# Two-layer network: neighbourhood attention, long convolution and product-key expert lookup

A Trainium2 kernel in raw Bass, and a series of changes to it. Each change is traced through the code, then its result is given.

The kernel runs two layers, each with a modulation, a mixing stage (windowed attention with a gate in the first layer, a long convolution in a cosine and sine basis in the second), a residual norm and an expert lookup. In `experts`, Vector selects 32 expert slots per section, and Pool gathers their rows in groups of `RING` = 8 into `u_ring` and `v_ring`. Vector reduces each `u_ring` row to a dot product, Scalar applies Gelu and builds scaled identity matrices in the two halves of `diagonal`, and the matmuls add the weighted `v_ring` rows into PSUM. Semaphores with running counts order the engines: `dots_done` and `v_used`, primed by memsets in layer 0, give the ring slots back to Pool, while `u_landed`, `v_landed`, `weights_ready` and `diagonals_ready` pass data forward.

## The inputs

The reference program's inputs, by name, type and shape:

~~~text
x: float32 [1, 512, 1024]
c: float32 [1, 1024]
ctx: float32 [1, 256, 1024]
c_ctx: float32 [1024]
mod_w: float32 [2, 1024, 6144]
mod_b: float32 [2, 6144]
ln_g: float32 [2, 2, 1024]
ln_b: float32 [2, 2, 1024]
ab_w_in: float32 [1, 1024, 2560]
ab_w_out: float32 [1, 1024, 1024]
na_rpb: float32 [1, 8, 15, 31]
gm_w_s: float32 [1, 4, 128, 128]
gm_b_s: float32 [1, 4, 128]
hy_w_in: float32 [1, 1024, 3072]
hy_b_in: float32 [1, 3072]
hy_conv_w: float32 [1, 3, 3072]
hy_conv_b: float32 [1, 3072]
hy_ffn_w1: float32 [1, 33, 64]
hy_ffn_b1: float32 [1, 64]
hy_ffn_f1: float32 [1, 64]
hy_ffn_w2: float32 [1, 64, 64]
hy_ffn_b2: float32 [1, 64]
hy_ffn_f2: float32 [1, 64]
hy_ffn_w3: float32 [1, 64, 2048]
hy_d: float32 [1, 1024]
hy_w_out: float32 [1, 1024, 1024]
peer_wq: float32 [2, 1024, 2048]
peer_keys: float32 [2, 8, 2, 128, 128]
peer_u: float32 [2, 16384, 1024]
peer_v: float32 [2, 16384, 1024]
~~~

## The kernel

This version passes the check below. Parts that the changes do not touch are left out, as marked.

~~~python
from contextlib import ExitStack
from types import SimpleNamespace
import numpy as np
import concourse.bass as bass
from concourse import mybir
F32 = mybir.dt.float32
U32 = mybir.dt.uint32
ALU = mybir.AluOpType
ACT = mybir.ActivationFunctionType
AX_X = mybir.AxisListType.X
P = 128
D = 1024
SEQ = 512
CTX = 256
KT = D // P
TT = SEQ // P
CT = CTX // P
HALF = 512
ALPHA = 4 ** 0.25
EPS = 1e-5
HEADS = 8
HEAD_DIM = 64
GRID_W = 64
GRID_ROWS = SEQ // GRID_W
WIN_COLS = 16
NA_DIM = HEADS * HEAD_DIM
KEYS_ALL = SEQ + CTX
RPB_ROWS = 2 * 8 - 1
TAB = RPB_ROWS - 1
MASKED = -1e30
GROUPS = 4
PEER_HEADS = 8
NKEYS = 128
TOPK = 16
SLOTS = PEER_HEADS * TOPK
HP = 2 * PEER_HEADS
RING = 8
LOWEST = -3.4e38
NFFT = 2 * SEQ
EMB = 33
FFN = 64
MAGIC = 1.5 * 2 ** 23
TWO_PI_HIGH = 6.28125
TWO_PI_MID = float(np.floor((2 * np.pi - TWO_PI_HIGH) * 2 ** 21) / 2 ** 21)
TWO_PI_LOW = float(2 * np.pi - TWO_PI_HIGH - TWO_PI_MID)
PI_BELOW = float(np.nextafter(np.float32(np.pi), np.float32(0)))
class Chain:
    def __init__(self, semaphore):
        self.semaphore, self.count = semaphore, 0
    def mark(self, instruction):
        instruction.then_inc(self.semaphore, 1)
        self.count += 1
    def wait(self, engine):
        engine.wait_ge(self.semaphore, self.count)
    def link(self, engine, instruction):
        self.mark(instruction)
        self.wait(engine)
class SelectionChain(Chain):
    def __init__(self, semaphore):
        super().__init__(semaphore)
        self.each, self.before = None, 0
    def begin(self, nth):
        if self.each is None and self.count:
            self.each = self.count
        self.before = (nth - 1) * self.each if self.each else 0
        self.count = 0
    def wait(self, engine):
        engine.wait_ge(self.semaphore, self.before + self.count)
        engine.nop(nofuse=True)
def setup(nc, m, a):
    with ExitStack() as scope:
        cond = scope.enter_context(nc.sbuf_tensor("cond", [P, 2, KT], F32))
        cond_silu = scope.enter_context(nc.sbuf_tensor("cond_silu", [P, 2, KT], F32))
        block = scope.enter_context(nc.Block(no_gpsimd_drain=True))
        @block.sync
        def _(sp):
            sp.dma_start(cond[:, 0, :], a["c"].rearrange("a (p k) -> p (a k)", k=KT)).then_inc(m.setup_landed, 16)
            sp.dma_start(cond[:, 1, :], a["c_ctx"].rearrange("(p k) -> p k", k=KT)).then_inc(m.setup_landed, 16)
            sp.dma_start(m.ident[:], a["ident"]).then_inc(m.setup_landed, 16)
            sp.dma_start(m.ranks[:], a["ranks"]).then_inc(m.setup_landed, 16)
            sp.dma_start(m.x[:], a["x"][0].rearrange("(t p) d -> p t d", p=P)).then_inc(m.setup_landed, 16)
            sp.dma_start(m.xm[:, 0:CT, :], a["ctx"][0].rearrange("(t p) d -> p t d", p=P)).then_inc(m.setup_landed, 16)
        @block.scalar
        def _(act):
            act.wait_ge(m.setup_landed, 96)
            act.activation(cond_silu[:], cond[:], ACT.Silu).then_inc(m.silu_done, 1)
        @block.vector
        def _(dve):
            m.vector.mark(dve.memset(m.ones[:], 1.0))
            dve.wait_ge(m.silu_done, 1)
            m.vector.link(dve, dve.tensor_copy(m.cond_wide[:], cond_silu[:].unsqueeze(3).to_broadcast([P, 2, KT, P])))
def modulation(nc, m, a, layer):
# ... lines 93 to 99 left out
    with ExitStack() as scope:
        w = scope.enter_context(nc.sbuf_tensor(f"mod_w{layer}_sb", [P, ring, KT, HALF], F32))
        b = scope.enter_context(nc.sbuf_tensor(f"mod_b{layer}_sb", [1, ring, HALF], F32))
        block = scope.enter_context(nc.Block(no_gpsimd_drain=True))
        @block.sync
        def _(sp):
            for n in range(blocks):
                if n >= ring:
                    last = max(i for i, (block_n, _) in enumerate(products) if block_n == n - ring)
                    sp.wait_ge(m.mod_row_ready, done_before + last + 1)
                sp.dma_start(w[:, n % ring], weights[:, :, n * HALF:(n + 1) * HALF]).then_inc(m.mod_landed[n % ring], 16)
                sp.dma_start(b[:, n % ring], biases[:, n * HALF:(n + 1) * HALF]).then_inc(m.mod_landed[n % ring], 16)
# ... lines 112 to 123 left out
        def _(dve):
            for i, (n, who) in enumerate(products):
                dve.wait_ge(m.mod_row_ready, done_before + i + 1)
                is_scale = n * HALF // D in (1, 4)
                cols = slice(n * HALF, (n + 1) * HALF)
                out = m.mod[:, cols] if who == 0 else m.xm[:, 2:4, :].rearrange("p t d -> p (t d)")[:, cols]
                dve.tensor_scalar_add(out, m.psum[:, i % 4, :], 1.0 if is_scale else 0.0).then_inc(m.mod_row_taken, 1)
def project(nc, m, a):
# ... lines 132 to 135 left out
    with ExitStack() as scope:
        w = scope.enter_context(nc.sbuf_tensor("ab_w_sb", [P, 2, KT, HALF], F32))
        h = scope.enter_context(nc.sbuf_tensor("h_rows0", [P, 2, D], F32))
        block = scope.enter_context(nc.Block(no_gpsimd_drain=True))
        @block.sync
        def _(sp):
            for n in range(blocks):
                if n >= 2:
                    last = max(i for i, product in enumerate(products) if product[0] == n - 2)
                    sp.wait_ge(m.proj_ready, last + 1)
                sp.dma_start(w[:, n % 2], weights[:, :, n * HALF:(n + 1) * HALF]).then_inc(m.proj_landed[n % 2], 16)
        @block.vector
        def _(dve):
            modulate_rows_vector(m, dve, h, TT + CT)
# ... lines 150 to 209 left out
def transpose_tile_scalar(m, act, t, i):
    for half in range(2):
        n = 2 * i + half
        act.wait_ge(m.rows_transposed, m.turned_before + n + 1)
        bank = m.psum[:, 4 + n % 4, :].rearrange("p (k n) -> p k n", k=4)
        act.copy(m.cols[:, 4 * half:4 * half + 4, t * P:(t + 1) * P], bank).then_inc(m.columns_ready, 1)
def mix(nc, m, a):
    items = [(head, t) for head in range(HEADS) for t in range(TT)]
    with ExitStack() as scope:
        table = scope.enter_context(nc.sbuf_tensor("bias_table", [P, 2, TAB, GRID_W], F32))
        window = scope.enter_context(nc.sbuf_tensor("window", [P, GRID_W], F32))
        w_s = scope.enter_context(nc.sbuf_tensor("w_s_sb", [P, GROUPS, P], F32))
        b_s = scope.enter_context(nc.sbuf_tensor("b_s_sb", [P, GROUPS], F32))
        logits = scope.enter_context(nc.sbuf_tensor("logits", [P, 2, KEYS_ALL], F32))
        probs_t = scope.enter_context(nc.sbuf_tensor("probs_t", [P, 2, KEYS_ALL], F32))
        neg_max = scope.enter_context(nc.sbuf_tensor("neg_max", [P, 2], F32))
        row_sum = scope.enter_context(nc.sbuf_tensor("row_sum", [P, 2], F32))
        inv_sum = scope.enter_context(nc.sbuf_tensor("inv_sum", [P, 2], F32))
        stats = scope.enter_context(nc.sbuf_tensor("gv_stats", [P, TT, 6], F32))
        moments = scope.enter_context(nc.sbuf_tensor("gv_moments", [P, TT, 2], F32))
# ... lines 230 to 233 left out
        def _(sp):
# ... lines 235 to 237 left out
            for head in range(HEADS):
                if head >= 2:
                    sp.wait_ge(m.scores_biased, TT * (head - 1))
                for r2 in range(2):
                    source = a["rpb_shifted"][head, :, 1 - r2:1 - r2 + TAB, :]
                    sp.dma_start(table[r2 * GRID_W:(r2 + 1) * GRID_W, head % 2], source).then_inc(m.table_landed[head % 2], 16)
        @block.vector
        def _(dve):
# ... lines 246 to 258 left out
            def gate(t):
                dve.wait_ge(m.mixed_ready, t + 1)
                for g in range(GROUPS):
                    cols = slice(g * P, (g + 1) * P)
                    last = dve.scalar_tensor_tensor(m.xm[:, t, HALF + g * P:HALF + (g + 1) * P], m.psum[:, mixed_bank, cols],
                                                    b_s[:, g:g + 1], m.gate_rows[:, t, cols], ALU.add, ALU.mult)
                last.then_inc(m.mixed_taken, 1)
            def bias_scores(i):
                head, t = items[i]
                if t == 0:
                    dve.wait_ge(m.table_landed[head % 2], 32 * (head // 2 + 1))
                    mask = window[:].unsqueeze(1).to_broadcast([P, TAB, GRID_W])
                    m.vector.link(dve, dve.tensor_tensor(table[:, head % 2], table[:, head % 2], mask, ALU.add))
                dve.wait_ge(m.scores_ready, i + 1)
# ... lines 273 to 281 left out
            def take_turned(i):
                dve.wait_ge(m.probs_turned, 2 * i + 1)
                if i >= 2:
                    dve.wait_ge(m.heads_out_ready, i - 1)
                dve.tensor_copy(probs_t[:, i % 2, 0:HALF], m.psum[:, turn_bank[0], :]).then_inc(m.turned_taken_vector, 1)
                dve.wait_ge(m.probs_ready, i + 1)
                m.vector.mark(dve.reciprocal(inv_sum[:, i % 2:i % 2 + 1], row_sum[:, i % 2:i % 2 + 1]))
            def take_out(i):
                head, t = items[i]
                m.vector.wait(dve)
                dve.wait_ge(m.heads_out_ready, i + 1)
                dve.tensor_scalar(m.xm[:, t, head * HEAD_DIM:(head + 1) * HEAD_DIM],
                                  m.psum[:, out_bank, (i % 2) * HEAD_DIM:(i % 2 + 1) * HEAD_DIM],
                                  inv_sum[:, i % 2:i % 2 + 1], None, ALU.mult).then_inc(m.heads_out_taken, 1)
            bias_scores(0)
            for t in range(TT):
                gate(t)
            for i in range(len(items)):
                if i + 1 < len(items):
                    bias_scores(i + 1)
                take_turned(i)
                take_out(i)
        @block.scalar
        def _(act):
            act.wait_ge(m.gv_var_ready, 1)
            act.activation(moments[:, :, 1], moments[:, :, 1], ACT.Sqrt).then_inc(m.gv_std_ready, 1)
            def take_ctx(i):
                act.wait_ge(m.scores_ready, i + 1)
                if i >= 2:
                    act.wait_ge(m.probs_turned, 2 * (i - 1))
                act.copy(logits[:, i % 2, SEQ:KEYS_ALL], m.psum[:, ctx_bank[i % 2], 0:CTX]).then_inc(m.ctx_scores_taken, 1)
            def exponentials(i):
                act.wait_ge(m.max_ready, i + 1)
                if i >= 2:
                    act.wait_ge(m.heads_out_taken, i - 1)
                act.activation(logits[:, i % 2, :], logits[:, i % 2, :], ACT.Exp, bias=neg_max[:, i % 2:i % 2 + 1],
                               accum_out=row_sum[:, i % 2:i % 2 + 1]).then_inc(m.probs_ready, 1)
            def take_turned(i):
                act.wait_ge(m.probs_turned, 2 * i + 2)
                if i >= 2:
                    act.wait_ge(m.heads_out_ready, i - 1)
                act.copy(probs_t[:, i % 2, HALF:KEYS_ALL], m.psum[:, turn_bank[1], 0:CTX]).then_inc(m.turned_taken_scalar, 1)
            take_ctx(0)
            exponentials(0)
            for i in range(len(items)):
                if i + 1 < len(items):
                    take_ctx(i + 1)
                take_turned(i)
                if i + 1 < len(items):
                    exponentials(i + 1)
        def scores(pe, i):
            head, t = items[i]
            part = slice((head % 2) * HEAD_DIM, (head % 2 + 1) * HEAD_DIM)
            if i >= 2:
# ... lines 336 to 342 left out
        def _(pe):
            pe.wait_ge(m.mix_consts_landed, 48)
            for t in range(TT):
# ... lines 346 to 352 left out
                if t == 0:
                    scores(pe, 0)
            for i, (head, t) in enumerate(items):
                if i + 1 < len(items):
                    scores(pe, i + 1)
                pe.wait_ge(m.probs_ready, i + 1)
# ... lines 359 to 393 left out
def norm_tile_scalar(m, act, moments):
    m.roots += 1
    act.wait_ge(m.var_ready, m.roots)
    act.activation(moments[:, 1:2], moments[:, 1:2], ACT.Sqrt).then_inc(m.std_ready, 1)
def residual(nc, m, a, layer):
    weights = (a["ab_w_out"] if layer == 0 else a["hy_w_out"])[0].rearrange("(k p) n -> p k n", p=P)
    turned_first = TT if layer == 0 else 0
    with ExitStack() as scope:
        w = scope.enter_context(nc.sbuf_tensor(f"w_out{layer}", [P, 2, KT, HALF], F32))
        ln = scope.enter_context(nc.sbuf_tensor(f"ln_mix{layer}", [P, 2, D], F32))
        scratch = scope.enter_context(nc.sbuf_tensor(f"scratch_mix{layer}", [P, D], F32))
        stats = scope.enter_context(nc.sbuf_tensor(f"stats_mix{layer}", [P, 2, 6], F32))
        moments = scope.enter_context(nc.sbuf_tensor(f"moments_mix{layer}", [P, 2], F32))
        block = scope.enter_context(nc.Block(no_gpsimd_drain=True))
        @block.sync
        def _(sp):
            for half in range(2):
                sp.dma_start(w[:, half], weights[:, :, half * HALF:(half + 1) * HALF]).then_inc(m.out_landed, 16)
            sp.dma_start(ln[:, 0, :], a["ln_g"][layer, 0:1, :].to_broadcast([P, D])).then_inc(m.ln_landed, 16)
            sp.dma_start(ln[:, 1, :], a["ln_b"][layer, 0:1, :].to_broadcast([P, D])).then_inc(m.ln_landed, 16)
# ... lines 414 to 433 left out
        def _(dve):
            dve.wait_ge(m.ln_landed, 32 * (2 * layer + 1))
            for t in range(TT):
                dve.wait_ge(m.mix_out_ready, layer * TT + t + 1)
                m.vector.link(dve, norm_tile_vector(m, dve, t, m.mod[:, 2 * D:3 * D], ln, scratch,
                                                    (2 * (t % 2), 2 * (t % 2) + 1), moments, stats))
                m.vector.link(dve, dve.tensor_tensor(m.xm[:, t, :], m.x[:, t, :], m.mod[:, 4 * D:5 * D], ALU.mult))
                dve.tensor_tensor(m.xm[:, t, :], m.xm[:, t, :], m.mod[:, 3 * D:4 * D], ALU.add).then_inc(m.tile_modulated, 1)
        @block.scalar
        def _(act):
            for t in range(turned_first):
                transpose_tile_scalar(m, act, t, t)
            for t in range(TT):
                norm_tile_scalar(m, act, moments)
                transpose_tile_scalar(m, act, t, turned_first + t)
    m.turned_before += 2 * (turned_first + TT)
def score_keys(nc, m, a, layer):
    weights = a["peer_wq"][layer].rearrange("(k p) n -> p k n", p=P)
    blocks = HP * P // HALF
    with ExitStack() as scope:
        w = scope.enter_context(nc.sbuf_tensor(f"wq{layer}", [P, 2, KT, HALF], F32))
        keys = scope.enter_context(nc.sbuf_tensor(f"keys{layer}", [P, HP, NKEYS], F32))
        query = scope.enter_context(nc.sbuf_tensor(f"query{layer}", [P, 2, SEQ], F32))
# ... lines 457 to 459 left out
        def _(sp):
            for n in range(blocks):
                if n >= 2:
                    sp.wait_ge(m.query_ready, done + 4 * (n - 1))
                sp.dma_start(w[:, n % 2], weights[:, :, n * HALF:(n + 1) * HALF]).then_inc(m.wq_landed[n % 2], 16)
                if n == 0:
                    sp.dma_start(keys[:], a["peer_keys_t"][layer].rearrange("h d k -> d h k")).then_inc(m.keys_landed, 16)
# ... lines 467 to 490 left out
        def _(act):
            for i in range(HP):
                act.wait_ge(m.query_ready, done + i + 1)
                if i >= 2:
                    act.wait_ge(m.key_scores_ready, done + i - 1)
                act.copy(query[:, i % 2, :], m.psum[:, i % 2, :]).then_inc(m.query_taken, 1)
        @block.vector
        def _(dve):
            m.vector.mark(dve.memset(m.scores[:, TT * 4, :], 0.0))
            by_tile = m.scores[:, 0:TT * 4, :].rearrange("p (t q) (j k) -> p t q j k", t=TT, j=4)
            for i in range(HP):
                dve.wait_ge(m.key_scores_ready, done + i + 1)
                dve.tensor_copy(by_tile[:, :, i // 4, i % 4, :],
                                m.psum[:, 2 + i % 2, :].rearrange("p (t k) -> p t k", t=TT)).then_inc(m.key_scores_taken, 1)
def experts(nc, m, a, layer):
    sections = SLOTS // 32
    groups = 32 // RING
    u_table, v_table = a[f"peer_u{layer}"], a[f"peer_v{layer}"]
    with ExitStack() as scope:
        def sb(name, shape, dtype=F32):
            return scope.enter_context(nc.sbuf_tensor(f"{name}{layer}", shape, dtype))
        idx = sb("idx", [P, (4 * TT + 1) * 32], U32)
        gates = sb("gates", [P, (4 * TT + 1) * 32])
        u_more = sb("u_more", [P, 2, D])
        v_ring = sb("v_ring", [P, RING, D])
        current = sb("current", [P, 2, RING], U32)
        dots = sb("dots", [P, 2, RING])
        acted = sb("acted", [P, 2, RING])
        weights = sb("weights", [P, 2, RING])
        diagonal = sb("diagonal", [P, 2, RING, P])
        zeros = sb("zeros", [1, HALF])
        ln = sb("ln_peer", [P, 2, D])
# ... lines 523 to 535 left out
        digits_f = sb("digits_f", [P, 2, 2, TOPK])
        match = sb("match", [P, 2, TOPK, TOPK])
        found = sb("found", [P, 2, 2 * TOPK])
        expd = sb("expd", [P, 2, TOPK])
# ... lines 540 to 545 left out
        def select(dve, section, nth):
            def rounds(values, remaining, tops, ats, n):
                for i in range(n):
                    m.select.mark(dve.max(tops[:, i, 0:8], values[:, i, :]))
                m.select.wait(dve)
                for i in range(n):
                    m.select.mark(dve.max_index(ats[:, i, 0:8], tops[:, i, 0:8], values[:, i, :]))
                    m.select.mark(dve.match_replace(remaining[:, i, :], tops[:, i, 0:8], values[:, i, :], LOWEST))
                m.select.wait(dve)
                for i in range(n):
                    m.select.mark(dve.max(tops[:, i, 8:16], remaining[:, i, :]))
                m.select.wait(dve)
                for i in range(n):
                    m.select.mark(dve.max_index(ats[:, i, 8:16], tops[:, i, 8:16], remaining[:, i, :]))
                m.select.wait(dve)
            m.select.begin(nth)
            m.select.link(dve, dve.tensor_copy(first[:].rearrange("p j k -> p (j k)"), m.scores[:, bass.ds(section, 1), :].squeeze(1)))
            rounds(first, rest, top, top_at, 4)
            m.select.mark(dve.tensor_copy(top_at_f[:], top_at[:]))
            sets = top[:].rearrange("p (h s) r -> p h s r", s=2)
            sets_at = top_at_f[:].rearrange("p (h s) r -> p h s r", s=2)
            square = [P, 2, TOPK, TOPK]
            m.select.link(dve, dve.tensor_tensor(sums[:].rearrange("p h (r s) -> p h r s", r=TOPK),
                                                 sets[:, :, 0, :].unsqueeze(3).to_broadcast(square),
                                                 sets[:, :, 1, :].unsqueeze(2).to_broadcast(square), ALU.add))
            rounds(sums, sums_rest, best, best_at, 2)
            dve.tensor_tensor(expd[:], best[:], best[:, :, 0:1].to_broadcast([P, 2, TOPK]), ALU.subtract).then_inc(m.shifted_ready, 1)
            m.select.mark(dve.tensor_single_scalar(digits[:, 0], best_at[:], 4, ALU.logical_shift_right))
            m.select.mark(dve.tensor_single_scalar(digits[:, 1], best_at[:], TOPK - 1, ALU.bitwise_and))
            m.select.wait(dve)
            m.select.link(dve, dve.tensor_copy(digits_f[:], digits[:]))
            for s in range(2):
                ranks = m.ranks[:].unsqueeze(1).unsqueeze(1).to_broadcast(square)
                m.select.link(dve, dve.tensor_tensor(match[:], digits_f[:, s].unsqueeze(3).to_broadcast(square), ranks, ALU.is_equal))
                m.select.link(dve, dve.tensor_tensor(match[:], match[:], sets_at[:, :, s, :].unsqueeze(2).to_broadcast(square), ALU.mult))
                m.select.link(dve, dve.tensor_reduce(found[:, s, :], match[:].rearrange("p h r s -> p (h r) s"), AX_X, ALU.add))
            m.select.link(dve, dve.scalar_tensor_tensor(found[:, 0, :], found[:, 0, :], float(NKEYS), found[:, 1, :], ALU.mult, ALU.add))
            m.select.mark(dve.tensor_copy(idx[:, bass.ds(section * 32, 32)], found[:, 0, :]))
            dve.wait_ge(m.exps_ready, nth)
            m.select.link(dve, dve.tensor_reduce(denom[:], expd[:], AX_X, ALU.add))
            m.select.link(dve, dve.reciprocal(denom[:], denom[:]))
            dve.tensor_tensor(gates[:, bass.ds(section * 32, 32)].rearrange("p (h r) -> p h r", h=2), expd[:],
                              denom[:].unsqueeze(2).to_broadcast([P, 2, TOPK]), ALU.mult).then_inc(m.section_selected, 1)
        @block.sync
        def _(sp):
            sp.dma_start(ln[:, 0, :], a["ln_g"][layer, 1:2, :].to_broadcast([P, D])).then_inc(m.ln_landed, 16)
            sp.dma_start(ln[:, 1, :], a["ln_b"][layer, 1:2, :].to_broadcast([P, D])).then_inc(m.ln_landed, 16)
            if layer == 1:
                for t in range(TT):
                    sp.wait_ge(m.tile_done, TT + t + 1)
                    sp.dma_start(a["out"][0, t * P:(t + 1) * P, :], m.x[:, t, :]).then_inc(m.out_stored, 16)
                sp.wait_ge(m.out_stored, 16 * TT)
        @block.gpsimd
        def _(pool):
            with pool.Fori(0, TT * sections) as s:
                pool.wait_ge(m.section_selected, sections_before + s + 1)
                for g in range(groups):
                    group = groups_before + s * groups + g
                    pool.tensor_copy(current[:, g % 2, :], idx[:, bass.ds(s * 32 + g * RING, RING)]).then_inc(m.current_ready, 1)
                    pool.wait_ge(m.dots_done, group * RING + RING)
                    pool.wait_ge(m.current_ready, group + 1)
                    pool.nop(nofuse=True)
                    for j in range(RING):
                        pool.indirect_dma_start(out=u_ring[j], out_offset=None, in_=u_table,
                                                in_offset=bass.IndirectOffsetOnAxis(ap=current[:, g % 2, j:j + 1], axis=0)).then_inc(m.u_landed[j], 16)
                    pool.wait_ge(m.v_used, group * RING + RING)
                    pool.nop(nofuse=True)
                    for j in range(RING):
                        pool.indirect_dma_start(out=v_ring[:, j, :], out_offset=None, in_=v_table,
                                                in_offset=bass.IndirectOffsetOnAxis(ap=current[:, g % 2, j:j + 1], axis=0)).then_inc(m.v_landed[j], 16)
        def norm(dve, t):
            if t == 0:
                dve.wait_ge(m.ln_landed, 32 * (2 * layer + 2))
            dve.wait_ge(m.experts_ready, layer * TT + t + 1)
            norm_tile_vector(m, dve, t, m.mod[:, 5 * D:6 * D], ln, scratch, (2 * t, 2 * t + 1), moments, stats).then_inc(m.tile_done, 1)
        @block.vector
        def _(dve):
            m.vector.mark(dve.memset(zeros[:], 0.0))
            if layer == 0:
                dve.memset(found[:], 0.0).then_inc(m.dots_done, RING)
                dve.memset(match[:], 0.0).then_inc(m.v_used, RING)
            m.vector.wait(dve)
            dve.engine_nop().then_inc(m.zeros_ready, 1)
            select(dve, 0, sections_before + 1)
            for t in range(TT):
                with dve.Fori(0, sections) as q:
                    section = t * sections + q
                    select(dve, section + 1, sections_before + section + 2)
                    for g in range(groups):
                        group = groups_before + section * groups + g
                        for j in range(RING):
                            dve.wait_ge(m.u_landed[j], (group + 1) * 16)
                            dve.tensor_tensor_reduce(out=u_ring[j], in0=u_ring[j], in1=m.xm[:, t, :], scale=1.0, scalar=0.0,
                                                     op0=ALU.mult, op1=ALU.add, accum_out=dots[:, g % 2, j:j + 1]).then_inc(m.dots_done, 1)
                        dve.wait_ge(m.acted_ready, group + 1)
                        dve.tensor_tensor(weights[:, g % 2, :], acted[:, g % 2, :], gates[:, bass.ds(section * 32 + g * RING, RING)],
                                          ALU.mult).then_inc(m.weights_ready, 1)
                if t >= 1:
                    norm(dve, t - 1)
            norm(dve, TT - 1)
        @block.scalar
        def _(act):
            def exponentials(nth):
                act.wait_ge(m.shifted_ready, nth)
                act.activation(expd[:], expd[:], ACT.Exp).then_inc(m.exps_ready, 1)
            exponentials(sections_before + 1)
            for t in range(TT):
                with act.Fori(0, sections) as q:
                    exponentials(sections_before + t * sections + q + 2)
                    for g in range(groups):
                        group = groups_before + (t * sections + q) * groups + g
                        act.wait_ge(m.dots_done, (group + 2) * RING)
                        act.activation(acted[:, g % 2, :], dots[:, g % 2, :], ACT.Gelu).then_inc(m.acted_ready, 1)
                        act.wait_ge(m.weights_ready, group + 1)
                        act.wait_ge(m.v_used, group * RING)
                        for j in range(RING):
                            last = act.activation(diagonal[:, g % 2, j, :], m.ident[:], ACT.Copy, scale=weights[:, g % 2, j:j + 1])
                        last.then_inc(m.diagonals_ready, 1)
                if t >= 1:
                    norm_tile_scalar(m, act, moments)
            norm_tile_scalar(m, act, moments)
        @block.tensor
        def _(pe):
            pe.wait_ge(m.zeros_ready, layer + 1)
            for t in range(TT):
                for half in range(2):
                    pe.matmul(m.psum[:, 2 * t + half, :], zeros[:, 0:P], zeros[:], start=True, stop=False)
                with pe.Fori(0, sections) as q:
                    for g in range(groups):
                        group = groups_before + (t * sections + q) * groups + g
                        pe.wait_ge(m.diagonals_ready, group + 1)
                        for j in range(RING):
                            pe.wait_ge(m.v_landed[j], (group + 1) * 16)
                            for half in range(2):
                                mm = pe.matmul(m.psum[:, 2 * t + half, :], diagonal[:, g % 2, j, :],
                                               v_ring[:, j, half * HALF:(half + 1) * HALF], start=False, stop=False)
                            mm.then_inc(m.v_used, 1)
                for half in range(2):
                    mm = pe.matmul(m.psum[:, 2 * t + half, :], zeros[:, 0:P], zeros[:], start=False, stop=True)
                mm.then_inc(m.experts_ready, 1)
def sine_vector(m, dve, out, product, bias, freq, turns):
    m.vector.link(dve, dve.tensor_scalar(out, product, bias, freq, ALU.add, ALU.mult))
    m.vector.link(dve, dve.tensor_scalar(turns, out, 1 / (2 * np.pi), MAGIC, ALU.mult, ALU.add))
    m.vector.link(dve, dve.tensor_scalar_add(turns, turns, -MAGIC))
    for part in (TWO_PI_HIGH, TWO_PI_MID, TWO_PI_LOW):
        m.vector.link(dve, dve.scalar_tensor_tensor(out, turns, -part, out, ALU.mult, ALU.add))
    dve.tensor_scalar(out, out, PI_BELOW, -PI_BELOW, ALU.min, ALU.max).then_inc(m.angle_ready, 1)
def filter_spectrum(nc, m, a):
    with ExitStack() as scope:
        def sb(name, shape):
            return scope.enter_context(nc.sbuf_tensor(name, shape, F32))
        position = sb("position", [EMB, SEQ])
        w1, w2, w3 = sb("ffn_w1", [EMB, FFN]), sb("ffn_w2", [FFN, FFN]), sb("ffn_w3", [FFN, 2 * D])
        ffn = sb("ffn_vectors", [FFN, 4])
        hidden = sb("hidden", [FFN, 2, SEQ])
        turns = sb("turns", [FFN, SEQ])
        decay = sb("decay", [P, 2, D])
        fwd, bwd = sb("fwd", [P, TT, D]), sb("bwd", [P, TT, D])
# ... lines 704 to 802 left out
def hyena_project(nc, m, a):
    tiles = 3 * KT
    weights = a["hy_w_in"][0].rearrange("(k p) n -> p k n", p=P)
    with ExitStack() as scope:
        w = scope.enter_context(nc.sbuf_tensor("hy_w_sb", [P, 2, KT, HALF], F32))
        h = scope.enter_context(nc.sbuf_tensor("h_rows1", [P, 2, D], F32))
        z = scope.enter_context(nc.sbuf_tensor("z_padded", [P, 2, SEQ + 2], F32))
        conv = scope.enter_context(nc.sbuf_tensor("conv", [P, SEQ], F32))
        vectors = scope.enter_context(nc.sbuf_tensor("hy_vectors_sb", [P, 5, tiles], F32))
        block = scope.enter_context(nc.Block(no_gpsimd_drain=True))
        @block.sync
        def _(sp):
            sp.dma_start(vectors[:], a["hy_vectors"]).then_inc(m.hy_vectors_landed, 16)
            for n in range(tiles // 4):
                if n >= 2:
                    sp.wait_ge(m.z_ready, 4 * (n - 1))
                sp.dma_start(w[:, n % 2], weights[:, :, n * HALF:(n + 1) * HALF]).then_inc(m.hy_landed[n % 2], 16)
# ... lines 820 to 863 left out
def convolve(nc, m, a):
    with ExitStack() as scope:
        def sb(name, shape):
            return scope.enter_context(nc.sbuf_tensor(name, shape, F32))
# ... lines 868 to 875 left out
        def _(sp):
            sp.dma_start(skip[:], a["hy_d_t"]).then_inc(m.inverse_landed, 16)
            sp.dma_start(cos_out[:], a["cos_out"].rearrange("(f p) t -> p f t", p=P)).then_inc(m.inverse_landed, 16)
            sp.dma_start(sin_out[:], a["sin_out"].rearrange("(f p) t -> p f t", p=P)).then_inc(m.inverse_landed, 16)
# ... lines 880 to 909 left out
        def _(act):
            for i in range(2 * TT):
                act.wait_ge(m.v_turned, i + 1)
                act.copy(v_rows[:, i // 2, (i % 2) * HALF:(i % 2 + 1) * HALF], m.psum[:, 4 + i % 4, :]).then_inc(m.v_rows_taken, 1)
# ... lines 914 to 918 left out
            for i in range(8):
                ft, cols = i // 2, slice((i % 2) * HALF, (i % 2 + 1) * HALF)
                dve.wait_ge(m.v_spectrum_ready, i + 1)
                v_re, v_im = m.psum[:, 2 * (i % 2), :], m.psum[:, 2 * (i % 2) + 1, :]
                k_re, k_im = m.k_re[:, ft, cols], m.k_im[:, ft, cols]
                m.vector.mark(dve.tensor_tensor(parts[:, 0, :], v_re, k_re, ALU.mult))
                m.vector.mark(dve.tensor_tensor(parts[:, 1, :], v_im, k_im, ALU.mult))
                m.vector.mark(dve.tensor_tensor(parts[:, 2, :], v_re, k_im, ALU.mult))
                dve.tensor_tensor(parts[:, 3, :], v_im, k_re, ALU.mult).then_inc(m.spectra_used, 1)
                m.vector.wait(dve)
                dve.wait_ge(m.spectra_used, i + 1)
                sign = minus[:, 0:1] if ft == 0 else minus[:, 1:2]
                m.vector.mark(dve.scalar_tensor_tensor(k_re, parts[:, 1, :], sign, parts[:, 0, :], ALU.mult, ALU.add))
                m.vector.mark(dve.tensor_tensor(k_im, parts[:, 2, :], parts[:, 3, :], ALU.add))
                m.vector.wait(dve)
                if ft == 0:
                    m.vector.link(dve, dve.tensor_copy(m.k_im[0:1, 0, cols], parts[0:1, 1, :]))
                dve.engine_nop().then_inc(m.spectra_multiplied, 1)
            dve.wait_ge(m.inverse_landed, 48)
            for k in range(KT):
                dve.wait_ge(m.y_ready, k + 1)
                dve.scalar_tensor_tensor(mixed[:], m.v_cols[:, k, :], skip[:, k:k + 1], m.psum[:, 4 + k % 4, :],
                                         ALU.mult, ALU.add).then_inc(m.y_taken, 1)
                dve.wait_ge(m.y_taken, k + 1)
                m.vector.link(dve, dve.tensor_tensor(m.cols[:, k, 0:SEQ], mixed[:], m.x0[:, k, :], ALU.mult))
SEMAPHORES = """
setup_landed silu_done mod_row_ready mod_row_taken vector_steps selection_steps
proj_ready proj_taken rows_ready rows_transposed columns_ready
mix_consts_landed scores_biased gv_var_ready gv_std_ready gv_ready mixed_ready mixed_taken scores_ready
probs_turned ctx_scores_taken max_ready probs_ready turned_taken_vector turned_taken_scalar
heads_out_ready heads_out_taken var_ready std_ready out_landed ln_landed mix_out_ready tile_modulated
query_ready query_taken keys_landed key_scores_ready key_scores_taken
section_selected shifted_ready exps_ready current_ready dots_done v_used acted_ready weights_ready
diagonals_ready zeros_ready experts_ready tile_done out_stored
ffn_landed hidden_ready angle_ready sine_ready filter_ready filter_taken parts_final abs_ready abs_summed
parts_ready dft_landed spectrum_ready spectrum_taken highest_ready highest_taken
hy_vectors_landed z_ready z_taken pads_ready conv_done
inverse_landed v_turned v_rows_taken v_spectrum_ready spectra_used spectra_multiplied y_ready y_taken
""".split()
SLOT_SEMAPHORES = {"mod_landed": 3, "proj_landed": 2, "table_landed": 2, "wq_landed": 2, "decay_landed": 2,
                   "hy_landed": 2, "u_landed": RING, "v_landed": RING}
def program(nc, a):
    with ExitStack() as whole:
        handles = {name: whole.enter_context(nc.semaphore(name)) for name in SEMAPHORES}
        handles |= {name: [whole.enter_context(nc.semaphore(f"{name}{j}")) for j in range(n)]
                    for name, n in SLOT_SEMAPHORES.items()}
        m = SimpleNamespace(**handles)
        m.vector = Chain(m.vector_steps)
        m.select = SelectionChain(m.selection_steps)
        m.rows_before = m.turned_before = m.norms = m.roots = 0
        def sb(scope, name, shape):
            return scope.enter_context(nc.sbuf_tensor(name, shape, F32))
        m.psum = whole.enter_context(nc.psum_tensor("psum", [P, 8, HALF], F32))
        m.x = sb(whole, "x_rows", [P, TT, D])
        m.xm = sb(whole, "xm_rows", [P, TT, D])
        m.mod = sb(whole, "mod_rows", [P, 6 * D])
        m.cols = sb(whole, "cols", [P, KT, KEYS_ALL])
        m.ident = sb(whole, "ident_sb", [P, P])
        m.ones = sb(whole, "ones", [P, P])
        m.ranks = sb(whole, "ranks_sb", [P, TOPK])
        m.cond_wide = sb(whole, "cond_wide", [P, 2, KT, P])
        m.x0 = m.xm[:].rearrange("p t (a n) -> p (t a) n", n=SEQ)
        setup(nc, m, a)
        modulation(nc, m, a, 0)
        with ExitStack() as scope:
            m.q_cols = sb(scope, "q_cols", [P, 4, SEQ])
            m.k_cols = sb(scope, "k_cols", [P, 4, KEYS_ALL])
            m.v_rows = sb(scope, "v_rows0", [P, TT + CT, NA_DIM])
            m.gate_rows = sb(scope, "gate_rows", [P, TT, D])
            project(nc, m, a)
            mix(nc, m, a)
        residual(nc, m, a, 0)
        with ExitStack() as scope:
            m.scores = sb(scope, "scores0", [P, 4 * TT + 1, 4 * NKEYS])
            score_keys(nc, m, a, 0)
            experts(nc, m, a, 0)
        modulation(nc, m, a, 1)
        with ExitStack() as scope:
            m.k_re, m.k_im = sb(scope, "k_re", [P, 4, D]), sb(scope, "k_im", [P, 4, D])
            m.cos_in, m.sin_in = sb(scope, "cos_in_sb", [P, TT, SEQ]), sb(scope, "sin_in_sb", [P, TT, SEQ])
            filter_spectrum(nc, m, a)
            m.v_cols = sb(scope, "v_cols", [P, KT, SEQ])
            hyena_project(nc, m, a)
            convolve(nc, m, a)
        residual(nc, m, a, 1)
        with ExitStack() as scope:
            m.scores = sb(scope, "scores1", [P, 4 * TT + 1, 4 * NKEYS])
            score_keys(nc, m, a, 1)
            experts(nc, m, a, 1)
def constants():
    f = np.float32
    col = np.arange(GRID_W)
    first = np.clip(col - WIN_COLS // 2, 0, GRID_W - WIN_COLS)
    inside = (col[None, :] >= first[:, None]) & (col[None, :] < first[:, None] + WIN_COLS)
    window = np.where(inside, 0.0, MASKED).astype(f)
    t = np.linspace(0.0, 1.0, SEQ, dtype=f)
    angle = (f(2.0 * np.pi) * np.arange(SEQ, dtype=f) / f(SEQ))[:, None]
    bands = np.linspace(1e-4, (EMB - 1) // 2 - 1, (EMB - 1) // 2, dtype=f)[None, :]
    position = np.concatenate([t[:, None], np.cos(bands * angle), np.sin(-bands * angle)], axis=1)
    deltas = np.abs(np.linspace(np.log(1e-2) / 1.5, np.log(1e-2) / 0.3, D, dtype=f))
    n = np.arange(SEQ)
    turn = 2 * np.pi * (np.outer(n, n) % NFFT) / NFFT
    alternating = 1.0 - 2.0 * (n % 2)
    cos_in, sin_in = np.cos(turn), np.sin(turn)
    weight = np.where(n == 0, 1.0, 2.0)[:, None] / NFFT
    cos_out, sin_out = weight * cos_in, weight * sin_in
    sin_in[:, 0] = alternating
    sin_out[0, :] = alternating / NFFT
    return {
        "ident": np.eye(P, dtype=f), "ranks": np.tile(np.arange(TOPK, dtype=f), (P, 1)),
        "window": np.concatenate([window, window]), "position": np.ascontiguousarray(position.T.astype(f)),
        "decay": np.exp(-t[:, None] * deltas[None, :]).astype(f),
        "cos_in": cos_in.astype(f), "sin_in": sin_in.astype(f), "cos_out": cos_out.astype(f), "sin_out": sin_out.astype(f),
    }
AS_THEY_COME = ("x", "c", "ctx", "c_ctx", "mod_w", "mod_b", "ln_g", "ln_b", "ab_w_in", "ab_w_out", "hy_w_in",
                "hy_ffn_w1", "hy_ffn_w2", "hy_ffn_w3", "hy_w_out", "peer_wq")
def laid_out(inputs):
    g = {name: np.asarray(value) for name, value in inputs.items()}
    arrays = {name: g[name] for name in AS_THEY_COME}
    for layer in range(2):
        arrays[f"peer_u{layer}"], arrays[f"peer_v{layer}"] = g["peer_u"][layer], g["peer_v"][layer]
    padded = np.pad(g["na_rpb"][0], ((0, 0), (0, 0), (GRID_W - WIN_COLS, GRID_W - WIN_COLS)))
    shifted = np.lib.stride_tricks.sliding_window_view(padded, GRID_W, axis=2)[:, :, ::-1, :]
    arrays["rpb_shifted"] = shifted.transpose(0, 2, 1, 3)
    arrays["gm_w_s_t"] = g["gm_w_s"][0].transpose(0, 2, 1)
    arrays["gm_b_s_t"] = g["gm_b_s"][0].T
    arrays["peer_keys_t"] = g["peer_keys"].transpose(0, 1, 2, 4, 3).reshape(2, HP, P, NKEYS)
    arrays["ffn_vectors"] = np.stack([g["hy_ffn_b1"][0], g["hy_ffn_f1"][0], g["hy_ffn_b2"][0], g["hy_ffn_f2"][0]], axis=1)
    per_feature = np.concatenate([g["hy_b_in"], g["hy_conv_b"], g["hy_conv_w"][0]])
    arrays["hy_vectors"] = per_feature.reshape(5, 3 * KT, P).transpose(2, 0, 1)
    arrays["hy_d_t"] = g["hy_d"][0].reshape(KT, P).T
    return {name: np.ascontiguousarray(value) for name, value in arrays.items()} | constants()
def kernel(**inputs):
    import concourse.bacc as bacc
    from concourse.bass_utils import run_bass_kernel_spmd
    nc = bacc.Bacc("TRN2", target_bir_lowering=False, num_devices=1)
    arrays = laid_out(inputs)
    a = {name: nc.dram_tensor(f"in_{name}", value.shape, mybir.dt.from_np(value.dtype), kind="ExternalInput").ap()
         for name, value in arrays.items()}
    a["out"] = nc.dram_tensor("out_x", (1, SEQ, D), F32, kind="ExternalOutput").ap()
    program(nc, a)
    result = run_bass_kernel_spmd(nc, [{f"in_{name}": value for name, value in arrays.items()}], core_ids=[0])
    return result.results[0]["out_x"]
~~~

## The check

Each version is built for the chip and then run in the instruction-level simulator with its race detector on. The run must end, and the outputs must be finite and agree with the reference within bounds. A version can fail by a data race (a PSUM bank conflict among them), a semaphore race, a deadlock, NaN or inf, wrong values, a read of memory that it has not written, or a refusal by the build. The simulator fills memory that was never written with NaN and refuses most reads of bytes that still belong to an earlier tile.

## Change 1, to the kernel above

~~~diff
--- before.py
+++ after.py
@@ -1,5 +1,4 @@
 from contextlib import ExitStack
-from types import SimpleNamespace
 import numpy as np
 import concourse.bass as bass
 from concourse import mybir
@@ -44,6 +43,9 @@
 TWO_PI_MID = float(np.floor((2 * np.pi - TWO_PI_HIGH) * 2 ** 21) / 2 ** 21)
 TWO_PI_LOW = float(2 * np.pi - TWO_PI_HIGH - TWO_PI_MID)
 PI_BELOW = float(np.nextafter(np.float32(np.pi), np.float32(0)))
+class Machine:
+    def __init__(self, semaphores):
+        self.__dict__.update(semaphores)
 class Chain:
     def __init__(self, semaphore):
         self.semaphore, self.count = semaphore, 0
@@ -602,13 +604,13 @@
                 for g in range(groups):
                     group = groups_before + s * groups + g
                     pool.tensor_copy(current[:, g % 2, :], idx[:, bass.ds(s * 32 + g * RING, RING)]).then_inc(m.current_ready, 1)
-                    pool.wait_ge(m.dots_done, group * RING + RING)
+                    pool.wait_ge(m.dots_done, (group + 1) * RING)
                     pool.wait_ge(m.current_ready, group + 1)
                     pool.nop(nofuse=True)
                     for j in range(RING):
                         pool.indirect_dma_start(out=u_ring[j], out_offset=None, in_=u_table,
                                                 in_offset=bass.IndirectOffsetOnAxis(ap=current[:, g % 2, j:j + 1], axis=0)).then_inc(m.u_landed[j], 16)
-                    pool.wait_ge(m.v_used, group * RING + RING)
+                    pool.wait_ge(m.v_used, (group + 2) * RING)
                     pool.nop(nofuse=True)
                     for j in range(RING):
                         pool.indirect_dma_start(out=v_ring[:, j, :], out_offset=None, in_=v_table,
@@ -623,7 +625,7 @@
             m.vector.mark(dve.memset(zeros[:], 0.0))
             if layer == 0:
                 dve.memset(found[:], 0.0).then_inc(m.dots_done, RING)
-                dve.memset(match[:], 0.0).then_inc(m.v_used, RING)
+                dve.memset(match[:], 0.0).then_inc(m.v_used, 2 * RING)
             m.vector.wait(dve)
             dve.engine_nop().then_inc(m.zeros_ready, 1)
             select(dve, 0, sections_before + 1)
@@ -657,7 +659,7 @@
                         act.wait_ge(m.dots_done, (group + 2) * RING)
                         act.activation(acted[:, g % 2, :], dots[:, g % 2, :], ACT.Gelu).then_inc(m.acted_ready, 1)
                         act.wait_ge(m.weights_ready, group + 1)
-                        act.wait_ge(m.v_used, group * RING)
+                        act.wait_ge(m.v_used, (group + 1) * RING)
                         for j in range(RING):
                             last = act.activation(diagonal[:, g % 2, j, :], m.ident[:], ACT.Copy, scale=weights[:, g % 2, j:j + 1])
                         last.then_inc(m.diagonals_ready, 1)
@@ -959,10 +961,9 @@
                    "hy_landed": 2, "u_landed": RING, "v_landed": RING}
 def program(nc, a):
     with ExitStack() as whole:
-        handles = {name: whole.enter_context(nc.semaphore(name)) for name in SEMAPHORES}
-        handles |= {name: [whole.enter_context(nc.semaphore(f"{name}{j}")) for j in range(n)]
-                    for name, n in SLOT_SEMAPHORES.items()}
-        m = SimpleNamespace(**handles)
+        m = Machine({name: whole.enter_context(nc.semaphore(name)) for name in SEMAPHORES}
+                    | {name: [whole.enter_context(nc.semaphore(f"{name}{j}")) for j in range(n)]
+                       for name, n in SLOT_SEMAPHORES.items()})
         m.vector = Chain(m.vector_steps)
         m.select = SelectionChain(m.selection_steps)
         m.rows_before = m.turned_before = m.norms = m.roots = 0
~~~

This change replaces `SimpleNamespace` with a `Machine` class, primes `v_used` with `2 * RING`, raises the Pool and Scalar `v_used` thresholds by `RING`, and rewrites the `dots_done` threshold. Two things are to be checked: whether every `v_used` wait counts the same completed groups as before in both layers, and whether `Machine` holds every semaphore and later attribute that `m` must provide.

`RING` is 8. The `match` memset now adds 16 to `v_used`, and PE adds one per slot through `mm.then_inc(m.v_used, 1)`, so after k groups the count is 16 + 8k. Pool's `(group + 2) * RING` is met at k = `group`: every earlier group has read `v_ring`. Scalar's `(group + 1) * RING` is met at k = `group` - 1, so `group` - 2, the last reader of `diagonal[:, g % 2]`, is finished; `groups` is 4, so parity carries over sections. The old pairs, 8 + 8k against 8·`group` + 8 and against 8·`group`, give the same two k. The priming happens only in layer 0, but the count and `group` both run on, so layer 1 sees the same shift on both sides. `(group + 1) * RING` for `dots_done` is the same number as before.

`Machine` receives one dictionary: the names of `SEMAPHORES` merged with the lists of `SLOT_SEMAPHORES`, entered on `whole` in the same order. `self.__dict__.update(semaphores)` makes each key an attribute. The object is an ordinary instance, so `m.vector = Chain(m.vector_steps)` and `m.turned_before += 2 * (turned_first + TT)` work on it.

Verdict: it passes the check.

Result: the version passed the check.

## Change 2, to the kernel above

~~~diff
--- before.py
+++ after.py
@@ -602,13 +602,13 @@
                 for g in range(groups):
                     group = groups_before + s * groups + g
                     pool.tensor_copy(current[:, g % 2, :], idx[:, bass.ds(s * 32 + g * RING, RING)]).then_inc(m.current_ready, 1)
-                    pool.wait_ge(m.dots_done, group * RING + RING)
+                    pool.wait_ge(m.dots_done, (group + 1) * RING)
                     pool.wait_ge(m.current_ready, group + 1)
                     pool.nop(nofuse=True)
                     for j in range(RING):
                         pool.indirect_dma_start(out=u_ring[j], out_offset=None, in_=u_table,
                                                 in_offset=bass.IndirectOffsetOnAxis(ap=current[:, g % 2, j:j + 1], axis=0)).then_inc(m.u_landed[j], 16)
-                    pool.wait_ge(m.v_used, group * RING + RING)
+                    pool.wait_ge(m.v_used, (group + 2) * RING)
                     pool.nop(nofuse=True)
                     for j in range(RING):
                         pool.indirect_dma_start(out=v_ring[:, j, :], out_offset=None, in_=v_table,
@@ -623,7 +623,7 @@
             m.vector.mark(dve.memset(zeros[:], 0.0))
             if layer == 0:
                 dve.memset(found[:], 0.0).then_inc(m.dots_done, RING)
-                dve.memset(match[:], 0.0).then_inc(m.v_used, RING)
+                dve.memset(match[:], 0.0).then_inc(m.v_used, 2 * RING)
             m.vector.wait(dve)
             dve.engine_nop().then_inc(m.zeros_ready, 1)
             select(dve, 0, sections_before + 1)
@@ -657,7 +657,7 @@
                         act.wait_ge(m.dots_done, (group + 2) * RING)
                         act.activation(acted[:, g % 2, :], dots[:, g % 2, :], ACT.Gelu).then_inc(m.acted_ready, 1)
                         act.wait_ge(m.weights_ready, group + 1)
-                        act.wait_ge(m.v_used, group * RING)
+                        act.wait_ge(m.v_used, (group + 1) * RING)
                         for j in range(RING):
                             last = act.activation(diagonal[:, g % 2, j, :], m.ident[:], ACT.Copy, scale=weights[:, g % 2, j:j + 1])
                         last.then_inc(m.diagonals_ready, 1)
~~~

This change primes `v_used` with `2 * RING`, raises the Pool and Scalar thresholds on it by `RING`, and writes Pool's `dots_done` threshold as `(group + 1) * RING`. Two things are to be checked: whether Scalar's `v_used` wait covers the last read of `diagonal[:, g % 2]`, and whether Pool's `v_used` wait is reachable at group 0 and protects `v_ring` in both layers.

Scalar writes `diagonal[:, g % 2]` for `group` and the matmuls of `group` - 2 read that half before, since `groups` = 4 keeps the parity. Priming gives 16 and PE adds 8 per group, the increment of each slot sitting on its second `half`; the Trainium skill's page "TensorE: Matmul & The Clock Gate" states that matmuls complete in program order, so that increment covers both halves. Scalar waits for 8·`group` + 8, which 16 + 8k reaches at k = `group` - 1. Groups 0 to `group` - 2 are done, and the half is free.

Pool waits for `(group + 2) * RING`. At group 0 this is 16, which the memset alone supplies, so no matmul of group 0 is needed. In general 16 + 8k reaches 8·`group` + 16 at k = `group`: all earlier groups have read `v_ring`, and the present one is not required. Layer 1 adds no priming, but the count and `group` both run on, so the same equation holds there. Pool's `dots_done` threshold, 8·`group` + 8, keeps its value.

Verdict: it passes the check.

Result: the version passed the check.

## Change 3, on top of change 1

~~~diff
--- before.py
+++ after.py
@@ -604,7 +604,7 @@
                 for g in range(groups):
                     group = groups_before + s * groups + g
                     pool.tensor_copy(current[:, g % 2, :], idx[:, bass.ds(s * 32 + g * RING, RING)]).then_inc(m.current_ready, 1)
-                    pool.wait_ge(m.dots_done, (group + 1) * RING)
+                    pool.wait_ge(m.dots_done, group * RING + RING)
                     pool.wait_ge(m.current_ready, group + 1)
                     pool.nop(nofuse=True)
                     for j in range(RING):
@@ -1039,7 +1039,8 @@
     for layer in range(2):
         arrays[f"peer_u{layer}"], arrays[f"peer_v{layer}"] = g["peer_u"][layer], g["peer_v"][layer]
     padded = np.pad(g["na_rpb"][0], ((0, 0), (0, 0), (GRID_W - WIN_COLS, GRID_W - WIN_COLS)))
-    shifted = np.lib.stride_tricks.sliding_window_view(padded, GRID_W, axis=2)[:, :, ::-1, :]
+    column = np.arange(GRID_W)
+    shifted = padded[:, :, (GRID_W - 1 - column)[:, None] + column[None, :]]
     arrays["rpb_shifted"] = shifted.transpose(0, 2, 1, 3)
     arrays["gm_w_s_t"] = g["gm_w_s"][0].transpose(0, 2, 1)
     arrays["gm_b_s_t"] = g["gm_b_s"][0].T
~~~

This change writes Pool's `dots_done` threshold as `group * RING + RING` and builds `shifted` by indexing `padded` with column arrays instead of a reversed sliding window. Two things are to be checked: whether the indexed `shifted` has the shape and element order that `rpb_shifted` needs, and whether the `dots_done` wait covers the last read of `u_ring` before the next gather.

The DMA in `mix` fills 64 partitions of `table` from `a["rpb_shifted"][head, :, 1 - r2:1 - r2 + TAB, :]`, so axis 1 of that array holds 64 offsets and the last axis 64 columns. Sixty-four windows of width 64 need a padded width of 127. Reversed, window w starts at 63 - w, and its element k is `padded[..., 63 - w + k]`. The new index is `(GRID_W - 1 - column)[:, None] + column[None, :]`, which is 63 - w + k at (w, k) and runs from 0 to 126. One index array after two full slices keeps the head and row axes in front, so `shifted` has the same four axes and values. The transpose and `np.ascontiguousarray` that follow are unchanged.

Vector's `tensor_tensor_reduce` reads and rewrites `u_ring[j]` and adds 1 to `dots_done`, which was primed with 8. After k groups the count is 8 + 8k. Pool waits for `group * RING + RING`, reached at k = `group`, so every earlier reduction has completed before the gather overwrites a slot. `(group + 1) * RING` in the version it starts from is the same number.

Verdict: it passes the check.

Result: the version passed the check.

## Change 4, to the kernel above

~~~diff
--- before.py
+++ after.py
@@ -657,7 +657,7 @@
                         act.wait_ge(m.dots_done, (group + 2) * RING)
                         act.activation(acted[:, g % 2, :], dots[:, g % 2, :], ACT.Gelu).then_inc(m.acted_ready, 1)
                         act.wait_ge(m.weights_ready, group + 1)
-                        act.wait_ge(m.v_used, group * RING)
+                        act.wait_ge(m.v_used, (group + 1) * RING)
                         for j in range(RING):
                             last = act.activation(diagonal[:, g % 2, j, :], m.ident[:], ACT.Copy, scale=weights[:, g % 2, j:j + 1])
                         last.then_inc(m.diagonals_ready, 1)
~~~

This change raises the `v_used` threshold that Scalar awaits before writing `diagonal` from `group * RING` to `(group + 1) * RING`. Two things are to be checked: whether `v_used` can reach that threshold at every group without needing the `diagonals_ready` increment that follows, and whether the matmuls have finished with `diagonal[:, g % 2]` before Scalar rewrites it.

`v_used` is primed with 8 and rises by 8 per group of matmuls. Scalar now waits for 8·`group` + 8, which 8 + 8k reaches at k = `group`, so all groups up to `group` - 1 must be multiplied. At group 0 the priming is enough. For a later group, PE's work on `group` - 1 needs `diagonals_ready` at `group`, which Scalar raised one iteration earlier, and `v_landed[j]` at 16·`group`. Pool issues that gather once `v_used` holds 8·`group`, that is after `group` - 2, and it has done so by then: Scalar has already taken the `dots_done` of `group`, whose `u_ring` gathers Pool issues after it. PE has no other wait inside its loop. None of these needs the `diagonals_ready` increment behind Scalar's wait, so the threshold is always reached.

`diagonal` has two halves chosen by `g % 2`, and with `groups` = 4 the half of `group` was last read by `group` - 2. The wait demands `group` - 1 as well, which PE multiplies after `group` - 2. The last matmul of each slot carries the increment, so both column halves have read the matrix before Scalar rewrites it. The cost is overlap between Scalar and PE.

Verdict: it passes the check.

Result: the version passed the check.

## Change 5, on top of change 2

~~~diff
--- before.py
+++ after.py
@@ -657,7 +657,7 @@
                         act.wait_ge(m.dots_done, (group + 2) * RING)
                         act.activation(acted[:, g % 2, :], dots[:, g % 2, :], ACT.Gelu).then_inc(m.acted_ready, 1)
                         act.wait_ge(m.weights_ready, group + 1)
-                        act.wait_ge(m.v_used, (group + 1) * RING)
+                        act.wait_ge(m.v_used, group * RING)
                         for j in range(RING):
                             last = act.activation(diagonal[:, g % 2, j, :], m.ident[:], ACT.Copy, scale=weights[:, g % 2, j:j + 1])
                         last.then_inc(m.diagonals_ready, 1)
~~~

This change lowers the `v_used` threshold that Scalar awaits before writing `diagonal` from `(group + 1) * RING` to `group * RING`, with the priming left at `2 * RING`. Two things are to be checked: whether the matmuls of `group - 2` have finished reading `diagonal[:, g % 2]` before Scalar overwrites it, and whether the `v_used`, `u_landed` and `dots_done` waits order Scalar after those matmuls.

With 16 primed and 8 per group from PE, `v_used` is 16 + 8k. Scalar's `group * RING` is reached at k = `group` - 2, which covers groups 0 to `group` - 3. At group 2 the threshold is 16, met by the priming alone, while `diagonal[:, 0]` is read by the matmuls of group 0. This wait by itself leaves that half unprotected.

The other waits carry the order. Scalar first waits for `dots_done` at 8·`group` + 16, which with 8 primed takes all reductions of `group`. Those wait for `u_landed[j]` at 16·(`group` + 1), raised by Pool's `u_ring` gathers of `group`. Pool issues these after passing its `v_used` wait of the previous group, 8·`group` + 8, reached at k = `group` - 1. The Trainium skill's page "DMA: Bandwidth & Descriptors" states that a DMA's semaphore wait happens on the issuing sequencer before dispatch. For group 2 the chain is: `v_used` 24 (group 0 multiplied), gather, `u_landed[j]` 48, `dots_done` 32, Scalar. The matmuls of `group` - 2 therefore precede the overwrite, and groups 0 and 1 write halves that no group has read.

Verdict: it passes the check.

Result: the version passed the check.
